# Gate-projection weights g1 and g2 loaded into weight slot 0 as two column halves, with per-half landing counts

A Trainium2 kernel in raw Bass, reviewed for correctness before it was run.

## The reference

~~~python
import math
import jax, jax.numpy as jnp
from jax import lax
import numpy as np
D_MODEL = 1024
BATCH = 1
SEQ = 256
DEPTH = 1
DEC_BATCH = 8
DEC_SEQ = 1
PAST_LEN = 2048
PAGE_SIZE = 128
N_META = 16
DN_HEADS = 4
DN_DK = 128
DN_DV = 128
DN_QK_W = DN_HEADS * DN_DK
DN_V_W = DN_HEADS * DN_DV
DN_CONV = 4
DN_CHUNK = 64
RW_HEADS = 8
RW_N = 64
RW_W = RW_HEADS * RW_N
RW_W_RANK = 64
RW_A_RANK = 64
RW_G_RANK = 128
PEER_HEADS = 8
PEER_NKEYS = 128
PEER_N = PEER_NKEYS * PEER_NKEYS
PEER_QDIM = 256
PEER_HALF = PEER_QDIM // 2
PEER_TOPK = 16
PEER_BLOCK = 256
NORM_EPS = 1e-6
GN_EPS = 64e-5
N_QKV = 2 * DN_QK_W + DN_V_W
O_Z = N_QKV
O_BETA = O_Z + DN_V_W
O_ALPHA = O_BETA + DN_HEADS
O_RW = O_ALPHA + DN_HEADS
N_RW = 3 * RW_W + RW_W_RANK + RW_A_RANK + RW_G_RANK
O_GATE = O_RW + N_RW
N_IN = O_GATE + 2 * D_MODEL
kernel_name = 'hybrid_deltanet_rwkv7_peer_meta_step'
def rmsnorm(x, g):
    xf = x.astype(jnp.float32)
    y = xf * lax.rsqrt(jnp.mean(xf * xf, -1, keepdims=True) + NORM_EPS) * g.astype(jnp.float32)
    return y.astype(x.dtype)
def l2norm(x):
    xf = x.astype(jnp.float32)
    return xf * lax.rsqrt(jnp.sum(xf * xf, -1, keepdims=True) + 1e-6)
def short_conv(u, buf, w):
    T = u.shape[1]
    up = jnp.concatenate([buf.astype(u.dtype), u], axis=1)
    y = up[:, 0:T] * w[0]
    for j in range(1, DN_CONV):
        y = y + up[:, j:j + T] * w[j]
    return jax.nn.silu(y), up[:, T:]
def dn_step(S, inp):
    q, k, v, g, beta = inp
    S = S * jnp.exp(g)[..., None, None]
    kv = jnp.einsum('bhkv,bhk->bhv', S, k)
    delta = (v - kv) * beta[..., None]
    S = S + k[..., :, None] * delta[..., None, :]
    return S, jnp.einsum('bhkv,bhk->bhv', S, q)
def dn_chunk(S, q, k, v, g, beta):
    L = q.shape[2]
    G = jnp.cumsum(g, -1)
    tri = jnp.tril(jnp.ones((L, L), bool))
    strict = jnp.tril(jnp.ones((L, L), bool), -1)
    decay = jnp.exp(jnp.where(tri, G[..., :, None] - G[..., None, :], -jnp.inf))
    kb = k * beta[..., None]
    A = jnp.where(strict, jnp.einsum('bhik,bhjk->bhij', kb, k) * decay, 0.0) + jnp.eye(L, dtype=q.dtype)
    rhs = jnp.concatenate([v * beta[..., None], kb * jnp.exp(G)[..., None]], -1)
    sol = lax.linalg.triangular_solve(A, rhs, left_side=True, lower=True, unit_diagonal=True)
    u, w = sol[..., :DN_DV], sol[..., DN_DV:]
    v_new = u - jnp.einsum('bhlk,bhkv->bhlv', w, S)
    qk = jnp.where(tri, jnp.einsum('bhik,bhjk->bhij', q, k) * decay, 0.0)
    o = jnp.einsum('bhlk,bhkv->bhlv', q * jnp.exp(G)[..., None], S) + jnp.einsum('bhij,bhjv->bhiv', qk, v_new)
    G_last = G[..., -1:]
    S = S * jnp.exp(G_last)[..., None] + jnp.einsum('bhlk,bhlv->bhkv', k * jnp.exp(G_last - G)[..., None], v_new)
    return S, o
def dn_chunked(S, q, k, v, g, beta, lead):
    B, H, T = g.shape
    S, o_lead = dn_chunk(S, q[:, :, :lead], k[:, :, :lead], v[:, :, :lead], g[:, :, :lead], beta[:, :, :lead])
    nc = (T - lead) // DN_CHUNK
    def split(a):
        a = a[:, :, lead:]
        return jnp.moveaxis(a.reshape((B, H, nc, DN_CHUNK) + a.shape[3:]), 2, 0)
    S, o_rest = lax.scan(lambda s, c: dn_chunk(s, *c), S, tuple(split(a) for a in (q, k, v, g, beta)))
    o_rest = jnp.moveaxis(o_rest, 0, 2).reshape(B, H, nc * DN_CHUNK, DN_DV)
    return S, jnp.concatenate([o_lead, o_rest], axis=2)
def rw_step(S, inp):
    r, w, k, v, a, b = inp
    sa = jnp.einsum('bhvk,bhk->bhv', S, a)
    S = S * w[:, :, None, :] + sa[..., :, None] * b[..., None, :] + v[..., :, None] * k[..., None, :]
    return S, jnp.einsum('bhvk,bhk->bhv', S, r)
def token_mixer(xn, conv_buf, s_dn, shift_buf, s_rw, p, lead):
    B, T, _ = xn.shape
    f32 = jnp.float32
    P = xn @ p['w_in']
    qkv, conv_new = short_conv(P[..., :N_QKV], conv_buf, p['dn_conv_w'])
    q = l2norm(qkv[..., :DN_QK_W].reshape(B, T, DN_HEADS, DN_DK)) * (DN_DK ** -0.5)
    k = l2norm(qkv[..., DN_QK_W:2 * DN_QK_W].reshape(B, T, DN_HEADS, DN_DK))
    v = qkv[..., 2 * DN_QK_W:].reshape(B, T, DN_HEADS, DN_DV).astype(f32)
    beta = jax.nn.sigmoid(P[..., O_BETA:O_ALPHA].astype(f32))
    g = -jnp.exp(p['dn_a_log'].astype(f32)) * jax.nn.softplus(P[..., O_ALPHA:O_RW].astype(f32) + p['dn_dt_bias'])
    S0 = s_dn.astype(f32)
    if lead is None:
        tm = lambda a: jnp.moveaxis(a, 1, 0)
        s_dn_new, o = lax.scan(dn_step, S0, (tm(q), tm(k), tm(v), tm(g), tm(beta)))
        o = jnp.moveaxis(o, 0, 1)
    else:
        hm = lambda a: jnp.moveaxis(a, 2, 1)
        s_dn_new, o = dn_chunked(S0, hm(q), hm(k), hm(v), hm(g), hm(beta), lead)
        o = jnp.moveaxis(o, 1, 2)
    z = P[..., O_Z:O_BETA].reshape(B, T, DN_HEADS, DN_DV).astype(f32)
    o_dn = (rmsnorm(o, p['dn_norm_w']) * jax.nn.silu(z)).reshape(B, T, DN_V_W).astype(xn.dtype)
    prw = P[..., O_RW:O_GATE]
    prev = jnp.concatenate([shift_buf.astype(prw.dtype), prw[:, :-1]], axis=1)
    mix = (prw + (prev - prw) * p['rw_mu']).astype(f32)
    shift_new = prw[:, -1:]
    c0 = 3 * RW_W
    r = mix[..., :RW_W]
    kr = mix[..., RW_W:2 * RW_W]
    vr = mix[..., 2 * RW_W:c0]
    wl = mix[..., c0:c0 + RW_W_RANK]
    al = mix[..., c0 + RW_W_RANK:c0 + RW_W_RANK + RW_A_RANK]
    gl = mix[..., c0 + RW_W_RANK + RW_A_RANK:]
    w_log = -jax.nn.softplus(-(p['rw_w0'] + jnp.tanh(wl) @ p['rw_w2'])) - 0.5
    decay = jnp.exp(-jnp.exp(w_log))
    a = jax.nn.sigmoid(p['rw_a0'] + al @ p['rw_a2'])
    gate = jax.nn.sigmoid(gl) @ p['rw_g2']
    hs = lambda t: t.reshape(B, T, RW_HEADS, RW_N)
    kk = l2norm(hs(kr * p['rw_k_k']))
    kr = kr * (1.0 + (a - 1.0) * p['rw_k_a'])
    r_h, k_h, v_h, a_h, w_h = hs(r), hs(kr), hs(vr), hs(a), hs(decay)
    tm = lambda t: jnp.moveaxis(t, 1, 0)
    s_rw_new, y = lax.scan(rw_step, s_rw.astype(f32), (tm(r_h), tm(w_h), tm(k_h), tm(v_h), tm(-kk), tm(kk * a_h)))
    y = jnp.moveaxis(y, 0, 1)
    mu = jnp.mean(y, -1, keepdims=True)
    var = jnp.mean(jnp.square(y - mu), -1, keepdims=True)
    y = ((y - mu) * lax.rsqrt(var + GN_EPS)).reshape(B, T, RW_W) * p['rw_gn_w'] + p['rw_gn_b']
    bonus = (jnp.sum(r_h * k_h * p['rw_r_k'], -1, keepdims=True) * v_h).reshape(B, T, RW_W)
    o_rw = ((y + bonus) * gate).astype(xn.dtype)
    ga = jax.nn.sigmoid(P[..., O_GATE:O_GATE + D_MODEL])
    gb = jax.nn.sigmoid(P[..., O_GATE + D_MODEL:])
    m = ga * (o_dn @ p['w_up_dn']) + gb * (o_rw @ p['w_up_rw'])
    out = m @ p['w_out']
    return out, (conv_new, s_dn_new.astype(s_dn.dtype), shift_new, s_rw_new.astype(s_rw.dtype))
def peer_ffn(x, wq, keys, u_tab, v_tab):
    M, D = x.shape
    nb = -(-M // PEER_BLOCK)
    xp = jnp.pad(x, ((0, nb * PEER_BLOCK - M), (0, 0))).reshape(nb, PEER_BLOCK, D)
    K = PEER_TOPK
    def block(xb):
        q = (xb @ wq).reshape(PEER_BLOCK, PEER_HEADS, 2, PEER_HALF)
        s = jnp.einsum('thpc,hpnc->thpn', q, keys)
        sv, si = lax.top_k(s, K)
        cand = (sv[:, :, 0, :, None] + sv[:, :, 1, None, :]).reshape(PEER_BLOCK, PEER_HEADS, K * K)
        cidx = (si[:, :, 0, :, None] * PEER_NKEYS + si[:, :, 1, None, :]).reshape(PEER_BLOCK, PEER_HEADS, K * K)
        cv, ci = lax.top_k(cand, K)
        eidx = jnp.take_along_axis(cidx, ci, -1)
        gates = jax.nn.softmax(cv.astype(jnp.float32), -1)
        h = jax.nn.gelu(jnp.einsum('thkd,td->thk', u_tab[eidx], xb).astype(jnp.float32))
        return jnp.einsum('thk,thkd->td', (gates * h).astype(xb.dtype), v_tab[eidx])
    return lax.map(block, xp).reshape(nb * PEER_BLOCK, D)[:M]
def layer(h, states, p, lead):
    conv_buf, s_dn, shift_buf, s_rw = states
    mix, new = token_mixer(rmsnorm(h, p['ln1']), conv_buf, s_dn, shift_buf, s_rw, p, lead)
    h = h + mix.astype(h.dtype)
    B, T, D = h.shape
    f = peer_ffn(rmsnorm(h, p['ln2']).reshape(B * T, D), p['peer_wq'], p['peer_keys'], p['peer_u'], p['peer_v'])
    return h + f.reshape(B, T, D).astype(h.dtype), new
def setup_inputs(seed: int = 0) -> dict:
    key = jax.random.key(seed)
    ks = iter(jax.random.split(key, 48))
    nrm = lambda shape, scale: jax.random.normal(next(ks), shape, jnp.float32) * scale
    L = DEPTH
    d = {}
    d['x_prompt'] = nrm((BATCH, SEQ, D_MODEL), 1.0)
    d['x_sample'] = nrm((DEC_BATCH, DEC_SEQ, D_MODEL), 1.0)
    d['cache_dn_conv'] = nrm((L, DEC_BATCH, DN_CONV - 1, N_QKV), 1.0)
    d['state_dn'] = nrm((L, DEC_BATCH, DN_HEADS, DN_DK, DN_DV), 0.3)
    d['cache_rw_shift'] = nrm((L, DEC_BATCH, 1, N_RW), 1.0)
    d['state_rw'] = nrm((L, DEC_BATCH, RW_HEADS, RW_N, RW_N), 1.0)
    d['meta_tokens'] = nrm((N_META, D_MODEL), 1.0)
    d['ln1'] = 1.0 + nrm((L, D_MODEL), 0.02)
    d['w_in'] = nrm((L, D_MODEL, N_IN), D_MODEL ** -0.5)
    d['dn_conv_w'] = nrm((L, DN_CONV, N_QKV), DN_CONV ** -0.5)
    d['dn_a_log'] = jnp.log(jax.random.uniform(next(ks), (L, DN_HEADS), jnp.float32, 1.0, 16.0))
    dt = jnp.exp(jax.random.uniform(next(ks), (L, DN_HEADS), jnp.float32, math.log(1e-3), math.log(1e-1)))
    d['dn_dt_bias'] = dt + jnp.log(-jnp.expm1(-dt))
    d['dn_norm_w'] = 1.0 + nrm((L, DN_DV), 0.02)
    d['rw_mu'] = jax.random.uniform(next(ks), (L, N_RW), jnp.float32, 0.0, 1.0)
    d['rw_w0'] = jax.random.uniform(next(ks), (L, RW_W), jnp.float32, -6.0, 1.0)
    d['rw_w2'] = nrm((L, RW_W_RANK, RW_W), 0.5 * RW_W_RANK ** -0.5)
    d['rw_a0'] = nrm((L, RW_W), 0.1)
    d['rw_a2'] = nrm((L, RW_A_RANK, RW_W), RW_A_RANK ** -0.5)
    d['rw_g2'] = nrm((L, RW_G_RANK, RW_W), RW_G_RANK ** -0.5)
    d['rw_k_k'] = 0.85 + nrm((L, RW_W), 0.02)
    d['rw_k_a'] = 1.0 + nrm((L, RW_W), 0.02)
    d['rw_r_k'] = nrm((L, RW_HEADS, RW_N), 0.1)
    d['rw_gn_w'] = 1.0 + nrm((L, RW_W), 0.02)
    d['rw_gn_b'] = nrm((L, RW_W), 0.02)
    d['w_up_dn'] = nrm((L, DN_V_W, D_MODEL), DN_V_W ** -0.5)
    d['w_up_rw'] = nrm((L, RW_W, D_MODEL), RW_W ** -0.5)
    d['w_out'] = nrm((L, D_MODEL, D_MODEL), D_MODEL ** -0.5)
    d['ln2'] = 1.0 + nrm((L, D_MODEL), 0.02)
    d['peer_wq'] = nrm((L, D_MODEL, PEER_HEADS * PEER_QDIM), D_MODEL ** -0.5)
    d['peer_keys'] = nrm((L, PEER_HEADS, 2, PEER_NKEYS, PEER_HALF), PEER_HALF ** -0.5)
    d['peer_u'] = nrm((L, PEER_N, D_MODEL), D_MODEL ** -0.5)
    d['peer_v'] = nrm((L, PEER_N, D_MODEL), PEER_HEADS ** -0.5)
    d['ln_f'] = 1.0 + nrm((D_MODEL,), 0.02)
    return d
def reference(x_prompt, x_sample, cache_dn_conv, state_dn, cache_rw_shift, state_rw, meta_tokens, ln1, w_in, dn_conv_w, dn_a_log, dn_dt_bias, dn_norm_w, rw_mu, rw_w0, rw_w2, rw_a0, rw_a2, rw_g2, rw_k_k, rw_k_a, rw_r_k, rw_gn_w, rw_gn_b, w_up_dn, w_up_rw, w_out, ln2, peer_wq, peer_keys, peer_u, peer_v, ln_f):
    Bp = x_prompt.shape[0]
    dt = x_prompt.dtype
    hp = jnp.concatenate([jnp.broadcast_to(meta_tokens.astype(dt), (Bp, N_META, D_MODEL)), x_prompt], axis=1)
    hs = x_sample
    zero_states = (jnp.zeros((Bp, DN_CONV - 1, N_QKV), dt), jnp.zeros((Bp, DN_HEADS, DN_DK, DN_DV), dt),
                   jnp.zeros((Bp, 1, N_RW), dt), jnp.zeros((Bp, RW_HEADS, RW_N, RW_N), dt))
    new_p, new_s = [], []
    for l in range(DEPTH):
        p = dict(ln1=ln1[l], w_in=w_in[l], dn_conv_w=dn_conv_w[l], dn_a_log=dn_a_log[l], dn_dt_bias=dn_dt_bias[l],
                 dn_norm_w=dn_norm_w[l], rw_mu=rw_mu[l], rw_w0=rw_w0[l], rw_w2=rw_w2[l], rw_a0=rw_a0[l],
                 rw_a2=rw_a2[l], rw_g2=rw_g2[l], rw_k_k=rw_k_k[l], rw_k_a=rw_k_a[l], rw_r_k=rw_r_k[l],
                 rw_gn_w=rw_gn_w[l], rw_gn_b=rw_gn_b[l], w_up_dn=w_up_dn[l], w_up_rw=w_up_rw[l], w_out=w_out[l],
                 ln2=ln2[l], peer_wq=peer_wq[l], peer_keys=peer_keys[l], peer_u=peer_u[l], peer_v=peer_v[l])
        hp, st_p = layer(hp, zero_states, p, N_META)
        hs, st_s = layer(hs, (cache_dn_conv[l], state_dn[l], cache_rw_shift[l], state_rw[l]), p, None)
        new_p.append(st_p)
        new_s.append(st_s)
    y_prompt = rmsnorm(hp[:, N_META:], ln_f)
    y_sample = rmsnorm(hs, ln_f)
    p_conv, p_dn, p_shift, p_rw = [jnp.stack(t) for t in zip(*new_p)]
    s_conv, s_dn, s_shift, s_rw = [jnp.stack(t) for t in zip(*new_s)]
    return (y_prompt, y_sample, p_conv, p_dn, p_shift, p_rw, s_conv, s_dn, s_shift, s_rw)
_drawn_inputs = setup_inputs
def setup_inputs(seed=0):
    import zlib
    import numpy as np
    out = dict(_drawn_inputs(seed))
    spreads = {}
    factors = {'rw_k_k': 10.953,
     'rw_k_a': 2.756,
     'rw_gn_w': 3.953,
     'rw_gn_b': 11.059,
     'ln_f': 7.367,
     'dn_norm_w': 6.673,
     'ln2': 3.34}
    for name, (base, spread) in spreads.items():
        noise = np.random.default_rng([zlib.crc32(name.encode()), seed]).standard_normal(out[name].shape)
        drawn = base * np.exp(spread * noise) if base else spread * noise
        out[name] = __import__('jax').numpy.asarray(drawn.astype(out[name].dtype))
    for name, factor in factors.items():
        out[name] = (out[name] * factor).astype(out[name].dtype)
    return out
~~~

## The kernel before

This version passed the check below.

Parts that the change does not touch are left out, as marked.

~~~python
from contextlib import ExitStack
import concourse.bass as bass
from concourse import mybir
F32 = mybir.dt.float32
U32 = mybir.dt.uint32
ALU = mybir.AluOpType
ACT = mybir.ActivationFunctionType
AX = mybir.AxisListType.X
D = 1024
KT = D // 128
SEQ, META, NS = 256, 16, 8
PAD = 16
TC, NCH = 96, 3
NP = TC * NCH
NC = NP + NS
T0 = PAD + META
NX = NC - T0
DH, DK = 4, 128
RH, RN = 8, 64
NQKV, OZ, OBETA, ORW, NRW = 1536, 1536, 2048, 2056, 1792
OGATE = ORW + NRW
PH, PK, PT = 8, 128, 16
SLOT = 4096
NCAND = 54
PAIRS = [(0, 1, 16), (1, 1, 8), (2, 2, 5), (4, 4, 3), (8, 8, 1)]
LEVELS = 6
EDEC = float(2.718281828459045 ** -0.5)
GELU_C = 0.7978845608028654
NEG = -3.0e38
PAR = [("ln1", 8), ("conv", 48), ("mu", 14), ("w0", 4), ("a0", 4), ("k_k", 4), ("k_a", 4), ("r_k", 4),
       ("gn_w", 4), ("gn_b", 4), ("dn_norm", 1)]
PAR_AT = {name: sum(n for _, n in PAR[:i]) for i, (name, _) in enumerate(PAR)}
PAR_ROWS = sum(n for _, n in PAR)
class Steps:
    def __init__(self, eng, sem, base=0):
        self.eng, self.sem, self.n, self.base = eng, sem, 0, base
    def __call__(self, instruction):
        instruction.then_inc(self.sem, 1)
        self.n += 1
    def sync(self, lag=0):
        if self.n > lag:
            self.eng.wait_ge(self.sem, self.base + self.n - lag)
class Signal:
    def __init__(self, sem, before):
        self.sem, self.before = sem, before
    def at(self, n):
        return self.before + n
def series(sem, *counts):
    return [Signal(sem, sum(counts[:i])) for i in range(len(counts))]
def hybrid_step(nc, x_prompt, x_sample, cache_dn_conv, state_dn, cache_rw_shift, state_rw, meta_tokens, ln1, w_in,
# ... lines 51 to 53 left out
    with ExitStack() as ctx:
        sb_all = ctx.enter_context(nc.sbuf_tensor("sb_all", [128, 52900], F32))
        bank = [ctx.enter_context(nc.psum_tensor(f"bank{i}", [128, 512], F32)) for i in range(4)]
        bank45 = ctx.enter_context(nc.psum_tensor("bank45", [128, 1024], F32))
        bank67 = ctx.enter_context(nc.psum_tensor("bank67", [128, 1024], F32))
        bank += [bank45[:, 0:512], bank45[:, 512:1024], bank67[:, 0:512], bank67[:, 512:1024]]
        def sem(name):
            return ctx.enter_context(nc.semaphore(name))
# ... lines 62 to 87 left out
        W = take(3 * SLOT)
        wslot = [view(W + i * SLOT, KT, 512) for i in range(3)]
        ident = view(take(128), 128)
        ones = view(take(128), 128)
# ... lines 92 to 94 left out
        LV = take((LEVELS + 1) * TC)
# ... lines 96 to 118 left out
        XN = take(KT * NC)
        xnT = view(XN, KT, NC)
        A, B, C, E, G, H = take(3652), take(4158), take(4144), take(4736), take(4608), take(2368)
        I1, I2, I3, I4, T = take(2304), take(1536), take(1536), take(1152), take(4608)
        X = take(776)
# ... lines 124 to 138 left out
        dmix = view(I2 + 500, 14, 8)
        shift_out = view(G, NRW)
        conv_out = view(I1, NQKV)
        ld, aa, kk, cum = (view(E + i * 4 * NC, 4, NC) for i in range(4))
        t0, t1, t2 = (view(B + i * 4 * NC, 4, NC) for i in range(3))
        gate, bonus = view(H, 4, NC), view(H + 4 * NC, 4, NC)
        ar = view(G, 4, 2, NP)
        bb = view(G + 8 * NP, 4, NP)
        kb = view(W + SLOT + 3 * 2304, 4, NP)
        zs = [view(B + 3584, NX), view(B + 3584 + NX, NX), view(C + 12 * NC, NX), view(C + 12 * NC + NX, NX)]
        def gates(n):
            return view(G + 12 * NP + n * NX if n < 4 else A + (n - 4) * NX if n < 12 else
                        (E + 4096, E + 4096 + NX, LV + 512, X + 512)[n - 12], NX)
        v_rw, b_rw, k_rw = view(T, 3, 512), view(T + 1536, 3, 512), view(T + 3072, 3, 512)
        qkv = view(C, 12, NC)
        sqb = view(B, 8, NC)
        rnb = view(E, 8, NC)
        gbc = view(I3, 12, 128)
        dec, edec, dst = view(A, 12, TC), view(A + 1152, 12, TC), view(A + 2304, 12, TC)
        qkh = view(I1, 8, NP)
        k_dn, v_dn = view(I2, 3, 512), view(I3, 3, 512)
        qkd = view(I4, 12, TC)
        bT = view(E, 12, TC)
        xx = view(E + 1152, 12, TC)
        yy = view(E + 2304, 12, TC)
        xT = view(B, 36, TC)
        akT, rbT, rkT = (view(W + SLOT + i * 2304, 24, TC) for i in range(3))
        S = A + 8 * NX
        s_dn_p = view(S, 512)
        s_rw_p = view(S + 1024, 4, 128)
        r_buf, u_buf, o_buf = view(S + 512, 512), view(G + 8 * NP, 512), view(G + 8 * NP + 512, 512)
        r_bufw, u_bufw = view(W + SLOT + 3 * 2304, 512), view(W + SLOT + 3 * 2304 + 512, 512)
        odn, orw = view(C, 4, NC), view(C + 4 * NC, 4, NC)
        sq_o, on_o = view(C + 8 * NC, 512), view(C + 8 * NC + 512, 512)
        yw_o, sqw_o = view(LV, 512), view(X, 512)
        items = []
        def item(name, source, slot, width=512):
            use = sum(1 for i in items if i[2] == slot)
            items.append((name, source, slot, width, use))
        def wcols(w, lo, n):
            return w[0].rearrange("(k p) n -> p k n", p=128)[:, :, lo:lo + n]
        for name, lo, n, slot in (("r", ORW, 512, 0), ("kr", ORW + 512, 512, 1), ("vr", ORW + 1024, 512, 2),
                                  ("wag", ORW + 1536, 256, 0), ("q", 0, 512, 1), ("k", 512, 512, 2),
                                  ("v", 1024, 512, 0), ("z", OZ, 512, 0), ("g0", OGATE, 512, 0),
                                  ("g1", OGATE + 512, 512, 0), ("g2", OGATE + 1024, 512, 0),
                                  ("g3", OGATE + 1536, 512, 0)):
            item(name, wcols(w_in, lo, n), slot, n)
        item("uprw", w_up_rw[0].rearrange("(k p) n -> p k n", p=128), 1)
        item("updn", w_up_dn[0].rearrange("(k p) n -> p k n", p=128), 2)
        item("out0", wcols(w_out, 0, 512), 0)
        item("out1", wcols(w_out, 512, 512), 1)
        for i in range(4):
            item(f"wq{i}", wcols(peer_wq, 512 * i, 512), (2, 0, 2, 2)[i])
        place = {i[0]: i for i in items}
        w_landed = [sem(f"w_landed{i}") for i in range(3)]
        x_in = sem("x_in")
        small_in = sem("small_in")
        par_in = sem("par_in")
        consts = sem("consts")
        pool_step = sem("pool_step")
        vec_step = sem("vec_step")
        act_step = sem("act_step")
        rs_ready = sem("rs_ready")
        xs_ready = sem("xs_ready")
        xT_t = sem("xT_t")
        xT_done = sem("xT_done")
        par2_ready = sem("par2_ready")
        proj_ready = sem("proj_ready")
        proj_used = sem("proj_used")
        out_dma = sem("out_dma")
        shift_sent = sem("shift_sent")
        conv_sent = sem("conv_sent")
        mix_ready = sem("mix_ready")
        kk0_ready = sem("kk0_ready")
        bonus_in = sem("bonus_in")
        bonus_done = sem("bonus_done")
        cum_ready = sem("cum_ready")
        rw_vec_ready = sem("rw_vec_ready")
        conv_done = sem("conv_done")
        qk_done = sem("qk_done")
        ln_done = sem("ln_done")
        g_ready = sem("g_ready")
        gb_in = sem("gb_in")
        dec_in = sem("dec_in")
        dec_ready = sem("dec_ready")
        kq_used = sem("kq_used")
        rwm_used = sem("rwm_used")
        inv_y = sem("inv_y")
        inv_y_used = sem("inv_y_used")
        inv_z = sem("inv_z")
        inv_z_used = sem("inv_z_used")
        inv_x = sem("inv_x")
        inv_x_used = sem("inv_x_used")
        inv_first = sem("inv_first")
        inv_c = sem("inv_c")
        rwb_ready = sem("rwb_ready")
        rwb_used = sem("rwb_used")
        dn_r = sem("dn_r")
        dn_r_done = sem("dn_r_done")
        dn_u = sem("dn_u")
        dn_u_done = sem("dn_u_done")
        dn_o = sem("dn_o")
        dn_o_used = sem("dn_o_used")
        dn_s = sem("dn_s")
        dn_s_done = sem("dn_s_done")
        dn_ss = sem("dn_ss")
        dn_root = sem("dn_root")
        dn_on = sem("dn_on")
        dn_ot = sem("dn_ot")
# ... lines 248 to 373 left out
        gexp, gsum, hdot, wgt = tiny(4, PT), tiny(4, 1), tiny(2, PT), tiny(2, PT)
        g1, g2 = tiny(PT), tiny(PT)
        selh, sel = tiny(16, 8), tiny(8)
        key_i = ctx.enter_context(nc.sbuf_tensor("key_i", [128, 2 * PT], U32))
        pos_i = ctx.enter_context(nc.sbuf_tensor("pos_i", [128, PT], U32))
        idx = ctx.enter_context(nc.sbuf_tensor("idx", [128, 4 * PT], U32))
# ... lines 380 to 439 left out
        UNITS, LAG = 17, PT + PT // 2
        NSLOT = 16 * PT + PT // 2
        BY_DVE = range(15 * PT + 8, 16 * PT)
        TILES = ((0, 8 * PT), (8 * PT, 15 * PT + 8), (16 * PT, NSLOT))
        def unit_slots(u):
            return PT if u < 16 else PT // 2
        QUERY_AT = {1: (2, 0), 3: (2, 1), 5: (2, 2), 7: (2, 3), 15: (3, 0), 21: (3, 1), 27: (3, 2), 33: (3, 3)}
        SCORE_AT = {11: 2, 39: 3}
        def score_bank(n):
            return 1 if n == 0 else 4 + n % 2
        def weighed(i):
            return i - sum(k < i for k in BY_DVE)
        def gather(pool, ring, landed, table, i):
            c = PT * (i // PT % 4) + i % PT
            pool.indirect_dma_start(ring[i % 8], None, table[0],
                                    bass.IndirectOffsetOnAxis(ap=idx[:, c:c + 1], axis=0)).then_inc(landed[i % 8], 16)
        def sample_rwkv(pool, step):
            g = nc.gpsimd
# ... lines 458 to 497 left out
        def pool_peer(pool, step):
# ... lines 499 to 508 left out
            for i in range(NSLOT + LAG):
# ... lines 510 to 517 left out
                if i >= LAG:
                    if i - LAG == 4:
                        pool.wait_ge(query_ready, 12)
                    if i - LAG - 8 in BY_DVE:
                        pool.wait_ge(v_added, i - LAG - 8 - BY_DVE[0] + 1)
                    elif i - LAG >= 8:
                        pool.wait_ge(v_free, weighed(i - LAG - 8) + 1)
                    gather(pool, vring, v_in, peer_v, i - LAG)
        def pe_rest(pe, mm, project):
# ... lines 527 to 555 left out
            for n in range(16):
                name, src = (("uprw", orw), ("updn", odn))[n // 8]
                if n % 8 == 0:
                    slot = wait_w(pe, name)
                    w = wslot[slot].rearrange("p k n -> p (k n)").rearrange("p (k n) -> p k n", k=4)
                if n == 2:
                    sample_tokens()
# ... lines 563 to 569 left out
                for k in range(4):
                    ins = mm(psv(n % 4, 128, NX), w[:, k, f * 128:f * 128 + 128], src[:, k, T0:NC], start=k == 0, stop=k == 3)
                ins.then_inc(up_ready, 1)
                if n >= 8:
                    outer_product(n - 8)
            def project_out(n):
                i, half = n // 2, n % 2
                slot = wait_w(pe, f"out{half}")
                rows, cols = (128, slice(128 * i, 128 * i + 128)) if i < 2 else (NS, slice(SEQ, SEQ + NS))
                for k in range(KT):
                    ins = mm(psv(n, rows, 512), mm_[:, k, cols], wslot[slot][:, k, :], start=k == 0, stop=k == KT - 1)
                ins.then_inc(h_ready, 1)
            def turn(i, n, b):
# ... lines 583 to 589 left out
            def query(hp, q, cols, m, out):
                slot = wait_w(pe, f"wq{hp}")
                if m >= 2:
                    pe.wait_ge(query_used.sem, query_used.at(m - 1))
                for k in range(KT):
                    ins = mm(out, wslot[slot][:, k, 128 * q:128 * q + 128], xn2T[:, k, cols],
                             start=k == 0, stop=k == KT - 1)
                ins.then_inc(query_ready, 1)
            def queries(hp, cols, m, place):
                for q in range(4):
                    query(hp, q, cols, m + q, place(q))
                pe.wait_ge(query_used.sem, query_used.at(m + 4))
            def query_all(hp, q):
# ... lines 603 to 655 left out
        def act_rest(act, step, fn, evacuate):
# ... lines 657 to 680 left out
            def softmax_exp(u):
                act.wait_ge(cv_ready, u + 1)
                fn(gexp[:, u % 4, :], cv[:, u % 2, :], ACT.Exp, bias=ncv0[:, u % 2:u % 2 + 1],
                   accum_out=gsum[:, u % 4, :]).then_inc(gexp_ready, 1)
            def query_out(hp, q, cols, m, src):
                if hp >= 2:
                    act.wait_ge(score, 3 * hp - 3)
                act.wait_ge(query_ready, m + 1)
                fn(qT[:, hp % 2, q, cols], src).then_inc(query_used.sem, 1)
            def queried(hp, cols, m, place):
                for q in range(4):
                    query_out(hp, q, cols, m + q, place(q))
            def queried_all(hp, q):
                query_out(hp, q, slice(0, NX), 4 * hp + 4 + q, psv(2 + q % 2, 128, NX))
            def scored(hp, i):
                n = 3 * hp + i
                act.wait_ge(score, n + 1)
                if i < 2:
                    dst = sc_all[:, 8 * i + 2 * hp:8 * i + 2 * hp + 2, :].rearrange("p u n -> p (u n)")
                else:
                    dst = ssc[0:NS, 512 * hp:512 * hp + 512]
                fn(dst, psv(score_bank(n), 128 if i < 2 else NS, 512)).then_inc(score_used, 1)
            def pair_scored(hp):
                for i in range(3):
                    scored(hp, i)
            def gelu(u):
                act.wait_ge(gelu_in, u + 1)
                fn(g2, g1, ACT.Tanh, scale=GELU_C).then_inc(tanh_ready, 1)
            def final_root(i):
                n = 128 if i < 2 else NS
# ... lines 711 to 713 left out
                fn(rs[0:n, i:i + 1], ss[0:n, i:i + 1], ACT.Sqrt, scale=1.0 / D, bias=eps[0:n, 0:1]).then_inc(froot, 1)
            def place_x(b, src):
                for half in range(2):
                    fn(psv(b + half, 128, 512), src[:, 512 * half:512 * half + 512]).then_inc(x_ready, 1)
            row_root(0, 128)
            act.wait_ge(consts, 2)
# ... lines 720 to 740 left out
            for u in range(UNITS):
                act.wait_ge(w_ready, u + 1)
                for j in range(unit_slots(u)):
                    i = PT * u + j
                    if i not in BY_DVE:
                        if i >= 8:
                            act.wait_ge(v_free, weighed(i) - 7)
                        out, src = (diag[:, j % 8, :], ident) if u < 16 else (diag[:, j % 8, 0:NS], sel)
                        fn(out, src, scale=wgt[:, u % 2, j:j + 1]).then_inc(diag_ready, 1)
                    if i - 4 in QUERY_AT:
                        queried_all(*QUERY_AT[i - 4])
# ... lines 752 to 768 left out
        def vec_rest(dve, step, v, tt, ts, stt, pc):
# ... lines 770 to 856 left out
            NTOP = 31
            def topk(u):
                k = Steps(dve, topk_step, u * NTOP)
                src = sc_all[:, u, :].rearrange("p (x n) -> p x n", x=2)
                c, q = PT * (u % 4), u % 2
                if u == 16:
# ... lines 863 to 869 left out
                for x in range(2):
                    k(v.max(best[:, x, 0:8], src[:, x, :]))
                k.sync()
                for x in range(2):
                    k(v.match_replace(curm[:, x, :], best[:, x, 0:8], src[:, x, :], NEG))
                    k(v.max_index(key_i[:, PT * x:PT * x + 8], best[:, x, 0:8], src[:, x, :]))
                k.sync()
                for x in range(2):
# ... lines 878 to 921 left out
            NGELU = 5
# ... lines 923 to 931 left out
            def weights(u):
                m, q = unit_slots(u), u % 2
                h, a, b = hdot[:, q, 0:m], g1[:, 0:m], g2[:, 0:m]
                k = Steps(dve, gelu_step, u * NGELU)
                if u >= 2:
# ... lines 937 to 964 left out
                        step(ins)
                ins.then_inc(fsq, 1)
            def final(i):
                n = 128 if i < 2 else NS
                dve.wait_ge(froot, i + 1)
                step(v.reciprocal(rs[0:n, i:i + 1], rs[0:n, i:i + 1]))
                step.sync()
                stt(xn2[0:n, i, :], htok[0:n, i, :], rs[0:n, i:i + 1], lnfrow[0:n], ALU.mult, ALU.mult).then_inc(y_ready, 1)
            dve.wait_ge(x_again, 48)
            dve.wait_ge(rows_in, 32)
            residual(0)
            residual(1)
            norm(0, 128)
            dve.wait_ge(consts, 2)
            step(v.tensor_reduce(sel, selh.rearrange("p h b -> p b h"), AX, ALU.add))
            residual(2)
            topk(0)
            residual(3)
            topk(1)
            norm(1, 128)
            residual(4)
            residual(5)
            dots(0, 0, 2)
            norm(2, NS)
            dots(0, 2, PT)
            weights(0)
            dots(1, 0, PT // 2)
            topk(2)
            dots(1, PT // 2, PT)
            for u in range(1, UNITS):
                if u > 1:
                    dots(u, 0, unit_slots(u))
                weights(u)
                if u == 9:
                    final_sum(0)
                if u + 2 < UNITS:
                    topk(u + 2)
                if u == 9:
                    final(0)
            for i in BY_DVE:
                dve.wait_ge(v_in[i % 8], 16 * (i // 8 + 1))
                dve.wait_ge(w_ready, 16)
                if i > BY_DVE[0]:
                    dve.wait_ge(v_added, i - BY_DVE[0])
                stt(htok[:, 1, :], vring[i % 8], wgt[:, 1, i % PT:i % PT + 1], htok[:, 1, :],
                    ALU.mult, ALU.add).then_inc(v_added, 1)
            dve.wait_ge(v_added, len(BY_DVE))
            final_sum(1)
            final(1)
            final_sum(2)
            final(2)
        TILE_ROWS = [128, 128, NS + META]
        def ccols(c):
            return slice(c * TC, (c + 1) * TC)
        def wait_w(eng, name):
            _, _, slot, _, use = place[name]
            eng.wait_ge(w_landed[slot], 16 * (use + 1))
            return slot
        freed, tiles = {}, 0
        for name, _, _, width, _ in items:
            if name == "uprw":
                break
            tiles += width // 128
            freed[name] = (proj_ready, tiles)
        freed.update(uprw=(up_ready, 8), updn=(up_ready, 16), out0=(h_ready, 5), out1=(h_ready, 6),
                     wq0=(query_ready, 8), wq1=(query_ready, 12), wq2=(query_ready, 16))
        FILL = [(name, f) for name in ("g1", "g2") for f in range(4)]
        block = ctx.enter_context(nc.Block())
        @block.sync
        def _(sp):
            sp.dma_start(xtok[:, 0, :], x_prompt[0, 0:128]).then_inc(x_in, 16)
            sp.dma_start(xtok[:, 1, :], x_prompt[0, 128:256]).then_inc(x_in, 16)
            sp.dma_start(xtok[0:NS, 2, :], x_sample[:, 0]).then_inc(x_in, 16)
            sp.dma_start(xtok[NS:NS + META, 2, :], meta_tokens).then_inc(x_in, 16)
            srcs = {"ln1": ln1, "mu": rw_mu, "w0": rw_w0, "a0": rw_a0, "k_k": rw_k_k, "k_a": rw_k_a, "gn_w": rw_gn_w,
                    "gn_b": rw_gn_b, "dn_norm": dn_norm_w}
            for name, n in PAR:
                if name == "conv":
                    src = dn_conv_w[0].rearrange("j (f p) -> (j f) p", p=128)
                elif name == "r_k":
                    src = rw_r_k[0].rearrange("(f a) n -> f (a n)", a=2)
                else:
                    src = srcs[name][0].rearrange("(f p) -> f p", p=128)
                sp.dma_start(parrow[PAR_AT[name]:PAR_AT[name] + n, :], src).then_inc(par_in, 16)
            sp.dma_start(cconv[0:24, :], cache_dn_conv[0].rearrange("b j n -> (b j) n")).then_inc(small_in, 16)
            sp.dma_start(cshift[0:8, :], cache_rw_shift[0, :, 0]).then_inc(small_in, 16)
            for n, (name, src, slot, width, use) in enumerate(items):
                if name == "g2":
                    emit_sample_rwkv_in(sp)
                if name == "uprw":
                    sp.wait_ge(inv_z_used, 18 * 3)
                    emit_states_in(sp, range(DH))
                    emit_sample_rwkv_out(sp)
                    sp.wait_ge(rw_y, NCH)
                if use > 0:
                    before = [i[0] for i in items if i[2] == slot][use - 1]
                    sp.wait_ge(*freed[before])
                if name in ("updn", "uprw"):
                    dst = wslot[slot].rearrange("p k n -> p (k n)").rearrange("p (k n) -> p k n", k=4)
                else:
                    dst = wslot[slot][:, :, 0:width]
                sp.dma_start(dst, src).then_inc(w_landed[slot], 16)
                if n == 0:
                    sp.dma_start(lora[0:64, :], rw_w2[0]).then_inc(small_in, 16)
                    sp.dma_start(lora[64:128, :], rw_a2[0]).then_inc(small_in, 16)
                    sp.dma_start(g2w, rw_g2[0]).then_inc(small_in, 16)
                    sp.dma_start(dtb, dn_dt_bias.broadcast_to([128, 4])).then_inc(small_in, 16)
                    sp.dma_start(alog, dn_a_log.broadcast_to([128, 4])).then_inc(small_in, 16)
                    sp.dma_start(wba, wcols(w_in, OBETA, 8)).then_inc(small_in, 16)
                if name == "v":
                    sp.wait_ge(shift_ready.sem, shift_ready.at(4))
                    sp.dma_start(p_shift[0], shift_out[0:1, :]).then_inc(shift_sent, 16)
                    sp.dma_start(s_shift[0, :, 0], shift_out[1:9, :]).then_inc(shift_sent, 16)
                    sp.dma_start(s_conv[0, :, 0:2], cache_dn_conv[0, :, 1:3]).then_inc(out_dma, 16)
                    sp.wait_ge(conv_ready.sem, conv_ready.at(3))
                    sp.dma_start(p_conv[0, 0], conv_out[0:3, :]).then_inc(conv_sent, 16)
                    sp.dma_start(s_conv[0, :, 2], conv_out[3:11, :]).then_inc(conv_sent, 16)
                if name == "uprw":
                    emit_x_again(sp)
                if name == "updn":
                    sp.wait_ge(proj_ready, 46)
                    sp.dma_start(keysT, peer_keys[0].rearrange("h s n c -> n (h s) c")).then_inc(keys_in, 16)
                if name == "updn":
                    emit_state_outputs(sp)
                if name == "out1":
                    emit_norm_rows(sp)
                    emit_sample_states(sp)
            emit_peer_io(sp)
        @block.gpsimd
        def _(pool):
            step = Steps(pool, pool_step)
            for t, v in ((ones, 1.0), (ident, 0.0), (halves, 0.0), (incl, 1.0), (strict, 1.0),
                         (level, 0.0), (reset, 1.0), (ba, 0.0), (prw[:, :, 0:1 + PAD], 0.0),
                         (pre[:, :, 0:3 + PAD], 0.0), (xnT[:, :, 0:PAD], 0.0)):
                step(nc.gpsimd.memset(t, v))
            step(nc.gpsimd.memset(eps[:, 0:1], 1e-6))
            step(nc.gpsimd.memset(eps[:, 1:2], DK * 1e-6))
            step(nc.gpsimd.memset(eps[:, 2:3], 64e-5))
            step.sync()
            step(nc.gpsimd.affine_select(out=ident, in_=ident, pattern=[[-1, 128]], compare_op=ALU.not_equal,
                                         fill=1.0, base=0, channel_multiplier=1))
            step.sync()
            step(nc.gpsimd.memset(halves[0:64, 0:64], 1.0))
            step.sync()
            step(nc.gpsimd.memset(halves[64:128, 64:128], 1.0))
            step.sync()
            step(nc.gpsimd.affine_select(out=incl, in_=incl, pattern=[[1, TC]], compare_op=ALU.is_ge, fill=0.0,
                                         base=0, channel_multiplier=-1))
            step(nc.gpsimd.affine_select(out=strict, in_=strict, pattern=[[1, TC]], compare_op=ALU.is_gt, fill=0.0,
                                         base=0, channel_multiplier=-1))
            for c in range(NCH):
                step(nc.gpsimd.memset(reset[:, c * TC:c * TC + 1], 0.0))
            odd = []
            for l in range(LEVELS + 1):
# ... lines 1119 to 1139 left out
        def _(pe):
# ... lines 1141 to 1164 left out
            def project(name, first=PAD, banks=0, part=(0, 4)):
                slot = wait_w(pe, name)
                for f in range(part[0], min(part[1], place[name][3] // 128)):
                    b = banks + tile[0] % 4
                    if tile[0] >= 4:
                        pe.wait_ge(proj_used, tile[0] - 3)
                    for k in range(KT):
                        ins = mm(psv(b, 128, NC - first), wslot[slot][:, k, f * 128:(f + 1) * 128], xnT[:, k, first:NC],
                                 start=k == 0, stop=k == KT - 1)
                    ins.then_inc(proj_ready, 1)
# ... lines 1175 to 1240 left out
            pe.wait_ge(proj_used, 34)
            pe.wait_ge(qk_done, 1)
            pe.wait_ge(dec_exp.sem, dec_exp.at(2 * NCH))
            for n in range(6):
                c, hp = n // 2, n % 2
                for s in range(2):
                    h = 2 * hp + s
                    ins = mm(psv(n, TC, 2, TC, at=2 * TC * s), qkv[:, 4 + h, ccols(c)], qkv[:, h:h + 5:4, ccols(c)])
                ins.then_inc(kq_ready.sem, 1)
            for n in range(6):
                if n >= 2:
                    pe.wait_ge(tok_ready.sem, tok_ready.at(n - 1))
                c, kv = n // 2, n % 2
                for f in range(4):
                    ins = nc.tensor.transpose(psv(6 + kv, TC, 128, at=128 * f), qkv[:, 4 + 4 * kv + f, ccols(c)], ident)
                ins.then_inc(tok_t.sem, 1)
            pe.wait_ge(tok_ready.sem, tok_ready.at(6))
            pe.wait_ge(rw_vec_ready, 1)
            for n in range(6):
                if n >= 2:
                    pe.wait_ge(prw_ready.sem, prw_ready.at(n - 1))
                c, src = n // 2, (bb, kb)[n % 2]
                for f in range(4):
                    ins = nc.tensor.transpose(psv(6 + n % 2, TC, 128, at=128 * f), src[:, f, ccols(c)], ident)
                ins.then_inc(prw_t.sem, 1)
            def rw_matrix(b, src, g, c, par):
                for s in range(2):
                    f = 2 * g + s
                    rows = slice(64 * par, 64 * par + 64)
                    ins = mm(psv(b, TC, 2, TC, at=2 * TC * s), src[rows, f, ccols(c)], ar[rows, f, :, ccols(c)])
                return ins
            pe.wait_ge(kq_used, 6)
            for n in range(12):
                if n >= 6:
                    pe.wait_ge(rwm_used, n - 5)
                rw_matrix(n % 6, kb, n // 6, n % 6 // 2, n % 2).then_inc(rwm_ready.sem, 1)
                if n >= 6:
                    x = n - 6
                    if x == 0:
                        pe.wait_ge(prw_ready.sem, prw_ready.at(6))
                        pe.wait_ge(kqp_ready, 1)
                    if x >= 2:
                        pe.wait_ge(svt_ready.sem, svt_ready.at(x - 1))
                    for f in range(4):
                        ins = nc.tensor.transpose(psv(6 + x % 2, NS, 128, at=128 * f), sv[:, x, f, :], ident)
                    ins.then_inc(svt_t, 1)
            pe.wait_ge(rwm_used, 12)
            pe.wait_ge(svt_ready.sem, svt_ready.at(6))
            mm(psv(7, 128, 32), ones, sdv[:, 2, :]).then_inc(kq_sum.sem, 1)
            fill = FILL[:]
            def fill_half(half):
                if not fill:
                    return
                name, f = fill[0]
                slot = wait_w(pe, name)
                t = tile[0]
                if half == 0:
                    pe.wait_ge(proj_used, t - 1)
                    if t % 2 == 1:
                        pe.wait_ge(kq_copied, 1)
                for k in range(4 * half, 4 * half + 4):
                    ins = mm(psv(6 + t % 2, 128, NX), wslot[slot][:, k, f * 128:(f + 1) * 128], xnT[:, k, T0:NC],
                             start=k == 0, stop=k == KT - 1)
                if half == 1:
                    ins.then_inc(proj_ready, 1)
                    tile[0] += 1
                    fill.pop(0)
            for g in range(3):
                if g > 0:
                    for n in range(6):
                        pe.wait_ge(inv_z_used, 18 * g)
                        rw_matrix(n, bb, g - 1, n // 2, n % 2).then_inc(rwb_ready, 1)
                    pe.wait_ge(rwb_used, 6 * g)
                for l in range(LEVELS + 1):
                    for s in range(3):
                        n = (g * LEVELS + l - 1) * 3 + s
                        if l >= 1:
                            pe.wait_ge(inv_c, g * LEVELS + l)
                            pe.wait_ge(inv_x_used, (g * LEVELS + l - 1) * 3 + s + 1)
                            for q in range(4):
                                m = 4 * s + q
                                ins = mm(psv(s, TC, TC, at=TC * q), ct[0:TC, m, :], xx[0:TC, m, :])
                            ins.then_inc(inv_y, 1)
                    for s in range(3):
                        n = (g * LEVELS + l - 1) * 3 + s
                        if l >= 1:
                            pe.wait_ge(inv_y_used, n + 1)
                            for q in range(4):
                                m = 4 * s + q
                                ins = mm(psv(3 + s, TC, TC, at=TC * q), yy[0:TC, m, :], xT[0:TC, 12 * g + m, :])
                            ins.then_inc(inv_z, 1)
                    if 1 <= l < LEVELS:
                        fill_half(0)
                    for s in range(3):
                        n = (g * LEVELS + l - 1) * 3 + s
                        if l < LEVELS:
                            nx = (g * LEVELS + l) * 3 + s
                            if l == 0:
                                pe.wait_ge(inv_first, g + 1)
                            else:
                                pe.wait_ge(inv_z_used, n + 1)
                            for q in range(4):
                                ins = nc.tensor.transpose(psv(s, TC, TC, at=TC * q),
                                                          xT[0:TC, 12 * g + 4 * s + q, :], ident[0:TC, 0:TC])
                            ins.then_inc(inv_x, 1)
                    if 1 <= l < LEVELS:
                        fill_half(1)
            assert not fill
            pe.wait_ge(proj_used, 42)
            def gate_tile(f, b):
                slot = wait_w(pe, "g3")
                for k in range(KT):
                    ins = mm(psv(b, 128, NX), wslot[slot][:, k, f * 128:(f + 1) * 128], xnT[:, k, T0:NC],
                             start=k == 0, stop=k == KT - 1)
                ins.then_inc(proj_ready, 1)
# ... lines 1356 to 1467 left out
        def _(act):
# ... lines 1469 to 1506 left out
            for n in range(12):
# ... lines 1508 to 1510 left out
                if n < 4:
                    ins = fn(ld[:, f, :], p, ACT.Sigmoid, bias=par[:, PAR_AT["w0"] + f:PAR_AT["w0"] + f + 1])
                elif n < 8:
                    ins = fn(aa[:, f, :], p, ACT.Sigmoid, bias=par[:, PAR_AT["a0"] + f:PAR_AT["a0"] + f + 1])
                else:
# ... lines 1516 to 1665 left out
        def _(dve):
# ... lines 1667 to 1679 left out
            for i in range(3):
                for half in range(2):
# ... lines 1682 to 1685 left out
                    for a, b in moves:
                        src = psv(2 * i + half, 128, 4, 128)[:, :, a]
                        n = a.stop - a.start
                        tt(xnT[:, ks, b], src, row(pc("ln1", 4 * half, 4), 128, 4, n), ALU.mult).then_inc(xT_done, 1)
            dve.wait_ge(par2_ready, 1)
            for f in range(14):
# ... lines 1692 to 1783 left out
            eye = ident[0:NS, 0:NS].unsqueeze(1).broadcast_to([NS, 4, NS])
            for i, src in enumerate((gt, bt)):
                ins = tt(gbs8[0:NS, 32 * i:32 * i + 32].rearrange("p (h b) -> p h b", h=4), row(src[0:NS, 3, :], NS, 4, NS),
                         eye, ALU.mult)
                if i == 0:
# ... lines 1789 to 1812 left out
            for c in range(NCH):
                e = edec[:, 4 * c:4 * c + 4, :]
                step(tt(qkh[:, 0:4, ccols(c)], qkv[:, 0:4, ccols(c)], e, ALU.mult))
                step(tt(qkh[:, 4:8, ccols(c)], qkv[:, 4:8, ccols(c)], e, ALU.mult))
            step(tt(dst[0:TC], dec[0:TC], strict[0:TC].unsqueeze(1).broadcast_to([TC, 12, TC]), ALU.mult))
            step.sync()
            tt(dec[0:TC], dec[0:TC], incl[0:TC].unsqueeze(1).broadcast_to([TC, 12, TC]), ALU.mult).then_inc(dec_ready, 1)
            dve.wait_ge(dec_ready, 1)
            for n in range(6):
# ... lines 1822 to 1824 left out
                for s in range(2):
                    h = 2 * hp + s
                    step(stt(bT[0:TC, 4 * c + h, :], p[:, s, 1, :], bt[0:TC, c, h:h + 1], dst[0:TC, 4 * c + h, :],
                             ALU.mult, ALU.mult))
                hs = slice(4 * c + 2 * hp, 4 * c + 2 * hp + 2)
# ... lines 1830 to 1965 left out
_INS = ["x_prompt", "x_sample", "cache_dn_conv", "state_dn", "cache_rw_shift", "state_rw", "meta_tokens", "ln1", "w_in",
# ... lines 1967 to 1969 left out
_OUTS = [(1, 256, 1024), (8, 1, 1024), (1, 1, 3, 1536), (1, 1, 4, 128, 128), (1, 1, 1, 1792), (1, 1, 8, 64, 64),
         (1, 8, 3, 1536), (1, 8, 4, 128, 128), (1, 8, 1, 1792), (1, 8, 8, 64, 64)]
def kernel(**inputs):
# ... lines 1973 to 1978 left out
    for name in _INS:
        a = _np.ascontiguousarray(inputs[name])
        arrays[f"in_{name}"] = a
        args.append(nc.dram_tensor(f"in_{name}", a.shape, _mybir.dt.from_np(a.dtype), kind="ExternalInput").ap())
    for i, shape in enumerate(_OUTS):
        args.append(nc.dram_tensor(f"out_{i}", shape, _mybir.dt.float32, kind="ExternalOutput").ap())
# ... lines 1985 to 1988 left out
~~~

## The change

The loads of `g1` and `g2` are each split into two DMAs of 256 columns, so that the first half can refill slot 0 as soon as the first two tiles of the previous weight have been projected. The table `landed` gives each item and half its cumulative count on the slot's landing semaphore. `fill_half` waits only for the half that holds its tile, so the tensor engine can start filling the inversion phase earlier.

~~~diff
--- before.py
+++ after.py
@@ -189,8 +189,16 @@
         item("out1", wcols(w_out, 512, 512), 1)
         for i in range(4):
             item(f"wq{i}", wcols(peer_wq, 512 * i, 512), (2, 0, 2, 2)[i])
         place = {i[0]: i for i in items}
+        IN_HALVES = ("g1", "g2")
+        landed, count = {}, [0, 0, 0]
+        for i in items:
+            if i[0] in IN_HALVES:
+                landed[i[0], 0] = 16 * (count[i[2]] + 1)
+                count[i[2]] += 1
+            count[i[2]] += 1
+            landed[i[0], 1] = 16 * count[i[2]]
         w_landed = [sem(f"w_landed{i}") for i in range(3)]
         x_in = sem("x_in")
         small_in = sem("small_in")
         par_in = sem("par_in")
@@ -1015,11 +1023,11 @@
             final(2)
         TILE_ROWS = [128, 128, NS + META]
         def ccols(c):
             return slice(c * TC, (c + 1) * TC)
-        def wait_w(eng, name):
-            _, _, slot, _, use = place[name]
-            eng.wait_ge(w_landed[slot], 16 * (use + 1))
+        def wait_w(eng, name, half=1):
+            slot = place[name][2]
+            eng.wait_ge(w_landed[slot], landed[name, half])
             return slot
         freed, tiles = {}, 0
         for name, _, _, width, _ in items:
             if name == "uprw":
@@ -1057,11 +1065,16 @@
                     emit_sample_rwkv_out(sp)
                     sp.wait_ge(rw_y, NCH)
                 if use > 0:
                     before = [i[0] for i in items if i[2] == slot][use - 1]
+                    if name in IN_HALVES:
+                        sp.wait_ge(freed[before][0], freed[before][1] - 2)
+                        sp.dma_start(wslot[slot][:, :, 0:256], src[:, :, 0:256]).then_inc(w_landed[slot], 16)
                     sp.wait_ge(*freed[before])
                 if name in ("updn", "uprw"):
                     dst = wslot[slot].rearrange("p k n -> p (k n)").rearrange("p (k n) -> p k n", k=4)
+                elif name in IN_HALVES:
+                    dst, src = wslot[slot][:, :, 256:512], src[:, :, 256:512]
                 else:
                     dst = wslot[slot][:, :, 0:width]
                 sp.dma_start(dst, src).then_inc(w_landed[slot], 16)
                 if n == 0:
@@ -1291,9 +1304,9 @@
             def fill_half(half):
                 if not fill:
                     return
                 name, f = fill[0]
-                slot = wait_w(pe, name)
+                slot = wait_w(pe, name, f // 2)
                 t = tile[0]
                 if half == 0:
                     pe.wait_ge(proj_used, t - 1)
                     if t % 2 == 1:
~~~

## The check

The check is the build for the chip, then a run in the instruction-level simulator with its race detector on. The run must end, and the outputs must be finite and agree with the reference within bounds. The ways it can end:

A. it passes
B. a data race: two accesses to the same memory (SBUF, PSUM or DRAM) that nothing orders, a PSUM bank conflict among them
C. a semaphore race: a wait that different increments can meet, or an increment or clear that is not ordered with a wait and can change what the wait sees
D. deadlock or hang: instructions wait on each other for ever, whether the build finds the cycle, the simulator stops, or the run times out
E. NaN or inf turns up in an output or on the way
F. wrong values: finite, but they differ from the reference by more than the check allows
G. a read of memory that was never written or still holds another tile's data, or an access out of bounds
H. the build refuses the kernel: no space, an operand or instruction that the hardware rules do not allow, or a check of the builder such as low-precision accumulation
I. the chip stops the program with an error

## The review, before the run

**Counts on slot 0.** The order is r, wag, v, z, g0, g1, g2, g3, out0, wq1. Landing totals are 16, 32, 48, 64, 80, then g1 at 96 and 112, g2 at 128 and 144, g3 at 160, out0 at 176 and wq1 at 192. Each split item issues two DMAs of 16, so the table agrees with the increments. Slots 1 and 2 keep their old counts. Later `wait_w` calls use the default `half=1` and so wait for the whole weight.

**Overwriting weights still in use.** Safe. `freed` is 34 for g0 and 38 for g1.
- The first g1 half waits for `proj_ready` 32, when g0 tiles 0 and 1 are finished. It writes columns 0:256, while tiles 2 and 3 read columns 256:512.
- The second g1 half waits for 34.
- g2 does the same at 36 and 38, because `FILL` runs g1 tiles 0 to 3 in order before g2.
- g3 still waits for 42.

**Tile against half.** Safe. `f // 2` sends tiles 0 and 1 to half 0 and tiles 2 and 3 to half 1, and the matmul slices `f * 128:(f + 1) * 128` stay inside that half. Both calls of `fill_half` for one tile use the same `f`.

**Deadlock.** Not seen. Sync waits for 32 then 34, and later for 36 then 38. The tensor engine reaches each count without needing the half that sync is about to send. `emit_sample_rwkv_in(sp)` keeps its place before g2.

**Shapes, bounds and numerics.** Both DMAs move [128, 8, 256] between matching slices, and the halves cover all 512 columns. `src` is rebound only after the first half is issued. Arithmetic and PSUM banks are unchanged.

**Least trusted: two DMAs in flight on one semaphore.** Before the change, each load on `w_landed[slot]` waited for the previous weight's projection. That projection had itself waited for the previous load. One DMA per slot semaphore was therefore outstanding at a time, and each threshold had one possible source.

Now half 0 of g1 is issued at `proj_ready` 32 and half 1 at 34. Between those counts the tensor engine runs g0 tiles 2 and 3, which depend on count 80. Neither sync nor the tensor engine waits for 96 before `sp.wait_ge(*freed[before])` lets half 1 go. Nothing orders half 0's completion before half 1's increments.

The semaphore stands at 80, and `wait_w(pe, "g1", 0)` asks for 96. Half 0's 16 can meet it. So can half 1's 16, or a mixture of the two such as 8 and 8. With such a mixture the matmul can read columns 0:256 before they have landed. The same happens for g2: the base is 112, the wait is for 128, and halves are issued at 36 and 38 with no wait for 128 between them.

Issuing both from the sync queue does not close this. The Trainium skill's page "DMA: Bandwidth & Descriptors" says completion is not FIFO per issuing engine. It describes this very case of two in-flight DMAs filling each other's count, and asks for one semaphore per in-flight slot.

In time, half 0 has a head start of about two projection tiles, so values may well come out right. A race detector that follows ordering rather than timing should still object to the wait for 96. The wait for 112 is sound because it needs all 32 increments. A separate semaphore for the first halves, or a sync wait for half 0 before half 1 is issued, would repair it.

The main route to a pass is a detector that treats DMAs of one queue as completing in order.

Chances: A 0.27, B 0.06, C 0.60, D 0.02, E 0.01, F 0.01, G 0.01, H 0.01, I 0.01.

Forecast: C

## The result

The version failed with a semaphore race.

~~~text
SemaphoreRace: PE (I-3202) waits for semaphore $100 w_landed0 >= 96, which can be met by SP (I-98) (incremented it to 96) and also by SP (I-100) (incremented it to 112): on hardware the wait may pass after either.
~~~

## The repair

A later version passed the same check. Against the failing version:

~~~diff
--- before.py
+++ after.py
@@ -187,23 +187,23 @@
         item("updn", w_up_dn[0].rearrange("(k p) n -> p k n", p=128), 2)
         item("out0", wcols(w_out, 0, 512), 0)
         item("out1", wcols(w_out, 512, 512), 1)
         for i in range(4):
             item(f"wq{i}", wcols(peer_wq, 512 * i, 512), (2, 0, 2, 2)[i])
         place = {i[0]: i for i in items}
         IN_HALVES = ("g1", "g2")
         landed, count = {}, [0, 0, 0]
         for i in items:
+            count[i[2]] += 1
+            landed[i[0], 1] = i[2], 16 * count[i[2]]
             if i[0] in IN_HALVES:
-                landed[i[0], 0] = 16 * (count[i[2]] + 1)
-                count[i[2]] += 1
-            count[i[2]] += 1
-            landed[i[0], 1] = 16 * count[i[2]]
+                count[1] += 1
+                landed[i[0], 0] = 1, 16 * count[1]
         w_landed = [sem(f"w_landed{i}") for i in range(3)]
         x_in = sem("x_in")
         small_in = sem("small_in")
         par_in = sem("par_in")
         consts = sem("consts")
         pool_step = sem("pool_step")
         vec_step = sem("vec_step")
         act_step = sem("act_step")
         rs_ready = sem("rs_ready")
@@ -1019,21 +1019,21 @@
             dve.wait_ge(v_added, len(BY_DVE))
             final_sum(1)
             final(1)
             final_sum(2)
             final(2)
         TILE_ROWS = [128, 128, NS + META]
         def ccols(c):
             return slice(c * TC, (c + 1) * TC)
         def wait_w(eng, name, half=1):
-            slot = place[name][2]
-            eng.wait_ge(w_landed[slot], landed[name, half])
-            return slot
+            signal, n = landed[name, half]
+            eng.wait_ge(w_landed[signal], n)
+            return place[name][2]
         freed, tiles = {}, 0
         for name, _, _, width, _ in items:
             if name == "uprw":
                 break
             tiles += width // 128
             freed[name] = (proj_ready, tiles)
         freed.update(uprw=(up_ready, 8), updn=(up_ready, 16), out0=(h_ready, 5), out1=(h_ready, 6),
                      wq0=(query_ready, 8), wq1=(query_ready, 12), wq2=(query_ready, 16))
         FILL = [(name, f) for name in ("g1", "g2") for f in range(4)]
@@ -1062,19 +1062,19 @@
                 if name == "uprw":
                     sp.wait_ge(inv_z_used, 18 * 3)
                     emit_states_in(sp, range(DH))
                     emit_sample_rwkv_out(sp)
                     sp.wait_ge(rw_y, NCH)
                 if use > 0:
                     before = [i[0] for i in items if i[2] == slot][use - 1]
                     if name in IN_HALVES:
                         sp.wait_ge(freed[before][0], freed[before][1] - 2)
-                        sp.dma_start(wslot[slot][:, :, 0:256], src[:, :, 0:256]).then_inc(w_landed[slot], 16)
+                        sp.dma_start(wslot[slot][:, :, 0:256], src[:, :, 0:256]).then_inc(w_landed[1], 16)
                     sp.wait_ge(*freed[before])
                 if name in ("updn", "uprw"):
                     dst = wslot[slot].rearrange("p k n -> p (k n)").rearrange("p (k n) -> p k n", k=4)
                 elif name in IN_HALVES:
                     dst, src = wslot[slot][:, :, 256:512], src[:, :, 256:512]
                 else:
                     dst = wslot[slot][:, :, 0:width]
                 sp.dma_start(dst, src).then_inc(w_landed[slot], 16)
                 if n == 0:
@@ -1299,19 +1299,21 @@
                     ins.then_inc(svt_t, 1)
             pe.wait_ge(rwm_used, 12)
             pe.wait_ge(svt_ready.sem, svt_ready.at(6))
             mm(psv(7, 128, 32), ones, sdv[:, 2, :]).then_inc(kq_sum.sem, 1)
             fill = FILL[:]
             def fill_half(half):
                 if not fill:
                     return
                 name, f = fill[0]
-                slot = wait_w(pe, name, f // 2)
+                slot = wait_w(pe, name, 0)
+                if f >= 2:
+                    wait_w(pe, name)
                 t = tile[0]
                 if half == 0:
                     pe.wait_ge(proj_used, t - 1)
                     if t % 2 == 1:
                         pe.wait_ge(kq_copied, 1)
                 for k in range(4 * half, 4 * half + 4):
                     ins = mm(psv(6 + t % 2, 128, NX), wslot[slot][:, k, f * 128:(f + 1) * 128], xnT[:, k, T0:NC],
                              start=k == 0, stop=k == KT - 1)
                 if half == 1:
~~~

## Which parts matter

Each of these was run through the same check:

- only the part of the repair at lines 1071 to 1071 (from `sp.dma_start(wslot[slot][:, :, 0:256], src[:, :, 0:256]).then_inc(w_la`) of the failing version: deadlocked ("DeadlockException: Deadlock detected! / simulate(): machine quiescent with 32 timeline(s) still parked — deadlock: /   core 0 I-124: parked on SemWait { wait: SyncWait { sync_type: semaphore, id: 115, ant_name: Some("proj_ready"), wait_mode: sem_ge_imm, wait_value: Some(38), wait_reg: None }, receive_overhead_ns: 0 }")
- only the part of the repair at lines 1308 to 1308 (from `slot = wait_w(pe, name, f // 2)`) of the failing version: failed with a semaphore race, as before
- the repair without its part at lines 1071 to 1071 (from `sp.dma_start(wslot[slot][:, :, 0:256], src[:, :, 0:256]).then_inc(w_la`) of the failing version: deadlocked ("DeadlockException: Deadlock detected! / simulate(): machine quiescent with 32 timeline(s) still parked — deadlock: /   core 0 I-122: parked on SemWait { wait: SyncWait { sync_type: semaphore, id: 115, ant_name: Some("proj_ready"), wait_mode: sem_ge_imm, wait_value: Some(36), wait_reg: None }, receive_overhead_ns: 0 }")
- the repair without its part at lines 1308 to 1308 (from `slot = wait_w(pe, name, f // 2)`) of the failing version: passed the check

## Why

**The fault.** Both halves of `g1` are sent on slot 0's landing semaphore. The first is sent by `sp.dma_start(wslot[slot][:, :, 0:256], src[:, :, 0:256]).then_inc(w_landed[slot], 16)`. The second is sent by the loop's common `sp.dma_start(dst, src).then_inc(w_landed[slot], 16)`.

Before `g1`, slot 0 has loaded r, wag, v, z and g0, so `w_landed0` stands at 80. The old table gives `landed["g1", 0]` = 96 and `landed["g1", 1]` = 112.

Between the halves SP waits only through `sp.wait_ge(*freed[before])`, which is `proj_ready` >= 34. PE reaches 34 by running the last two tiles of g0, which depend on count 80. PE does not wait for 96 until its first `fill_half` call, later in its code. No wait therefore puts the landing of the first half before the increments of the second.

Either DMA can lift the count to 96, and that is the tool's message: PE's wait "can be met by SP (I-98) (incremented it to 96) and also by SP (I-100) (incremented it to 112)". By the same reasoning the g2 wait for 128 has the same fault. So has the g1 wait for 112: SP sends g2's first half at `proj_ready` 36, which PE reaches after waiting only for 96, so that half's 16 can stand in for those of g1's second half. The run stopped at the first report and shows neither.

**What cures it.** The repair sends first halves on `w_landed[1]`. Slot 1 has loaded kr and q by then, so the new table gives:
- on `w_landed1`: g1 first half 48, g2 first half 64, then uprw 80 and out1 96;
- on `w_landed0`: g1 second half 96, g2 second half 112.

PE waited for q's 32 before projecting q, long before `proj_ready` 32. PE waits for 48 before the g1 tiles that bring `proj_ready` to 36, which releases g2's first half. The uprw load waits for `inv_z_used` 54, after all the fill tiles are done. Each semaphore thus has at most one of these loads outstanding, and each threshold has one source. This is a real ordering, not a silenced check.

**Which lines matter.** The DMA line at 1071 and the table that counts it must change together.
- With only line 1071 changed, PE waits for `w_landed0` >= 96 at g1 tiles 0 and 1 and for >= 112 at tiles 2 and 3. SP sends the second half of g1, waits at g2 for 36, sends g2's first half and then waits for 38. Only g1's second half reaches `w_landed0`, giving 96. PE stops at 112, while the next increment of that semaphore lies behind SP's wait for 38. The message shows the 38.
- With everything but line 1071, PE waits at g1 tile 0 for `w_landed1` >= 48. SP sends both g1 halves on `w_landed0` and then waits at g2 for 36. `w_landed1` stays at 32 and `proj_ready` at 34. The message shows the 36.

The `fill_half` edit at 1308 has nothing to do with the fault. Alone it left the race, and the repair without it passed. PE already waited for the first half at tiles 0 and 1, so waiting again at tiles 2 and 3 adds nothing. The table and `wait_w` edits were not run apart from each other; since the table now holds pairs, `wait_w` must unpack them.

**Not settled.** Whether the failing version would have computed wrong values in the simulator is not shown, because the race stopped the run first. A sync wait for the first half before the second is sent would order those two, but not g1's second half before g2's first, so by the code the wait for 112 would keep two sources; not run.

## On a chip

It could do harm: the first g1 or g2 gate tiles could be multiplied with columns 0:256 that still hold part of the previous weight, giving wrong gates and no error. This rests on the Trainium skill's page "DMA: Bandwidth & Descriptors", where a later DMA's engine completions fill an earlier one's count on a shared semaphore, with stale data observed on trn2. How often the first half's head start would hide it is not shown.

## The review in hindsight

The review chose C and named the wait that the tool reported. The deciding step was to ask what SP and PE wait for between the two halves: "Neither sync nor the tensor engine waits for 96 before `sp.wait_ge(*freed[before])` lets half 1 go." With the base of 80 worked out from the slot's order, this gave two sources for 96, exactly the pair in the message.

It did not stop at the agreement between table and increments, which was correct and would have hidden the fault. It also contrasted the old scheme, where each load on a slot waited for a projection that had itself waited for the previous load.

Its doubt was whether the detector would take DMAs of one queue as completing in order; the run shows that it did not. Its first suggested repair, a separate semaphore for the first halves, has the same effect as the shown repair, which reuses slot 1's semaphore while no other load on it is outstanding.

This sentence of it was wrong: "The wait for 112 is sound because it needs all 32 increments." g2's first half, sent at 36, can supply some of them while g1's second half is still in flight. For the same reason its second suggested repair, a sync wait between the halves, would leave that wait open.

## What to carry to other kernels

When a load is split into pieces that signal one semaphore and a wait asks for only some of them, check that something waits for the counted pieces before the next is issued; a matching table of cumulative counts does not order them. Check the wait for a load's full total in the same way: here the next load's first piece could be sent before that wait, and could fill it. Where such an ordering is missing, the pieces that can be in flight together need separate semaphores, unless every wait asks for all of them. When an increment moves to another semaphore, move every count that includes it in the same change: each half-made move here deadlocked. A borrowed semaphore must have no other load outstanding that could fill the count waited for in its place.
